# A change to a kernel

A Trainium2 kernel in Tile. Each change is traced through the code before it is run; then its result is given, and at the end why.

## The inputs

From the reference program:

~~~python
D_MODEL = 1024
BATCH = 1
SEQ = 512
DEPTH = 1
D_MIX = D_MODEL
N_MIXERS = 4
GROUP_W = D_MIX // N_MIXERS
HEAD_DIM = 64
N_HEADS_G = GROUP_W // HEAD_DIM
SSD_STATE = 128
SSD_CONV = 4
SSD_CHUNK = 128
RWKV_DECAY_LORA = 32
RWKV_A_LORA = 32
RWKV_GATE_LORA = 64
RWKV_GN_EPS = 64e-5
GLA_DK = GROUP_W // 2
GLA_HEAD_K = GLA_DK // N_HEADS_G
GLA_GATE_LORA = 16
GLA_GATE_TAU = 16.0
GLA_CHUNK = 64
MLSTM_CONV = 4
MLSTM_CHUNK = 64
N_EXPERTS = 32
TOP_K = 4
D_EXPERT = D_MODEL
SWIGLU_LIMIT = 7.0
SWIGLU_ALPHA = 1.702
EXPERT_BLOCK = 128
PLE_DIM = 256
DEEPNORM_ALPHA = (2 * DEPTH) ** 0.25
DEEPNORM_BETA = (8 * DEPTH) ** -0.25
LN_EPS = 1e-5
NORM_EPS = 1e-5
SSD_SPLITS = (GROUP_W, GROUP_W, SSD_STATE, SSD_STATE, N_HEADS_G)
RWKV_SPLITS = (GROUP_W, GROUP_W, GROUP_W, RWKV_DECAY_LORA, RWKV_A_LORA, RWKV_GATE_LORA)
GLA_SPLITS = (GLA_DK, GLA_DK, GROUP_W, GLA_GATE_LORA, GROUP_W)
MLSTM_SPLITS = (GROUP_W, GROUP_W, GROUP_W, N_HEADS_G, N_HEADS_G, GROUP_W)
~~~

The reference program's inputs, by name, type and shape:

~~~text
x: float32 [1, 512, 1024]
p: float32 [1, 1, 512, 256]
w_in: float32 [1, 1024, 3484]
w_out: float32 [1, 1024, 1024]
ln1_g: float32 [1, 1024]
ln1_b: float32 [1, 1024]
ssd_conv_w: float32 [1, 4, 512]
ssd_conv_b: float32 [1, 512]
ssd_a_log: float32 [1, 4]
ssd_dt_bias: float32 [1, 4]
ssd_d: float32 [1, 4]
ssd_norm_g: float32 [1, 256]
rwkv_mu: float32 [1, 896]
rwkv_w0: float32 [1, 256]
rwkv_w_up: float32 [1, 32, 256]
rwkv_a0: float32 [1, 256]
rwkv_a_up: float32 [1, 32, 256]
rwkv_g_up: float32 [1, 64, 256]
rwkv_k_k: float32 [1, 256]
rwkv_k_a: float32 [1, 256]
rwkv_r_k: float32 [1, 4, 64]
rwkv_ln_g: float32 [1, 256]
rwkv_ln_b: float32 [1, 256]
gla_gate_up: float32 [1, 16, 128]
gla_gate_b: float32 [1, 128]
gla_norm_g: float32 [1, 256]
mlstm_conv_w: float32 [1, 4, 512]
mlstm_conv_b: float32 [1, 512]
mlstm_i_b: float32 [1, 4]
mlstm_f_b: float32 [1, 4]
mlstm_norm_g: float32 [1, 256]
router_w: float32 [1, 1024, 32]
router_b: float32 [1, 32]
exp_w_gu: float32 [1, 32, 1024, 2048]
exp_b_gu: float32 [1, 32, 2048]
exp_w_down: float32 [1, 32, 1024, 1024]
exp_b_down: float32 [1, 32, 1024]
ple_gate_w: float32 [1, 1024, 1024]
ple_proj: float32 [1, 256, 1024]
ln2_g: float32 [1, 1024]
ln2_b: float32 [1, 1024]
~~~

## The kernel

This version passes the check below. Parts that the changes do not touch are left out, as marked.

~~~python
import math
from contextlib import ExitStack
import concourse.bass as bass
import concourse.tile as tile
from concourse import mybir
from concourse._compat import with_exitstack
F32 = mybir.dt.float32
F32R = mybir.dt.float32r
BF = mybir.dt.bfloat16
I32 = mybir.dt.int32
U32 = mybir.dt.uint32
AF = mybir.ActivationFunctionType
ALU = mybir.AluOpType
PSUM = bass.MemoryType.PSUM
DRAM = bass.MemoryType.DRAM
ALPHA = 2.0 ** 0.25
T = 512
D = 1024
E = 32
NT = 4
KT = 8
C0 = math.exp(-0.5)
SLOTS = {"rb": 14, "xh": 8, "wr": 2, "wh": 2, "wl": 2, "zb": 5, "zc": 7, "yy": 2, "rc": 4, "rd": 7, "mc": 6, "md": 4}
BANKS = {"r": 3, "o": 1, "p": 2, "m": 2}
RING2 = 9
BLOCKS = ["lora", "rk0", "rk1", "rr0", "rr1", "rv0", "rv1", "small", "sx0", "sx1", "sB", "sC",
          "mq0", "mq1", "mk0", "mk1", "gq", "gk"]
BI = {n: i for i, n in enumerate(BLOCKS)}
GROUPS = ["sz", "go", "mv", "gv", "mo"]
GI = {n: i for i, n in enumerate(GROUPS)}
PV = {}
def _pv(name, n):
    PV[name] = (sum(w for _, w in PV.values()), n)
for _n, _w in (("mu", 7), ("w0", 2), ("a0", 2), ("kk", 2), ("ka", 2), ("rk", 2), ("lng", 2), ("lnb", 2),
               ("scw", 16), ("scb", 4), ("ggb", 1), ("mcw", 16), ("mcb", 4)):
    _pv(_n, _w)
NPV = sum(w for _, w in PV.values())
@with_exitstack
def tile_hybrid_trunk(ctx: ExitStack, tc: tile.TileContext, A, out, dbg=None):
    nc = tc.nc
    v, s, g, pe, sy = nc.vector, nc.scalar, nc.gpsimd, nc.tensor, nc.sync
    const = ctx.enter_context(tc.tile_pool(name="const", bufs=1))
    dram = ctx.enter_context(tc.tile_pool(name="dram", bufs=1, space=DRAM))
    ident = const.tile([128, 128], F32, name="ident")
    g.memset(ident, 1.0)
    g.affine_select(out=ident, in_=ident, compare_op=ALU.is_equal, fill=0.0, base=0,
                    pattern=[[-1, 128]], channel_multiplier=1)
    ones = const.tile([128, 128], F32, name="ones")
    v.memset(ones, 1.0)
    tri = const.tile([128, 128], F32, name="tri")
    g.affine_select(out=tri, in_=ones, compare_op=ALU.is_ge, fill=0.0, base=0,
                    pattern=[[1, 128]], channel_multiplier=-1)
    x1d = dram.tile([T, D], F32, name="x1d")
    accd = dram.tile([T + 128, D], F32, name="accd")
    ovt = dram.tile([128, E + 2], F32, name="ovt")
    ove = dram.tile([128, 1], I32, name="ove")
    R = {
        "rankm": const.tile([128, NT, E], F32, name="rankm"),
        "aux": const.tile([128, NT, E, 6], BF, name="aux"),
        "cnt": const.tile([128, E], F32, name="cnt"),
        "biasd": dram.tile([96, 3 * D], BF, name="biasd"),
        "sel": const.tile([96, E], BF, name="sel"),
        "iota": const.tile([128, 128], BF, name="iota"),
        "trash": const.tile([128, 1], F32, name="trash"),
    }
    rbp = ctx.enter_context(tc.tile_pool(name="rbp", bufs=1))
    with ExitStack() as mix:
        mixers(tc, nc, A, rbp, dram, mix, ident, ones, tri, x1d, accd, R, dbg)
    if dbg is not None and "acc" not in dbg:
        return
    moe(ctx, tc, nc, A, ident, rbp, R, x1d, accd, ovt, ove, out, dbg)
def _rsqrt(nc, pool, y, x, scale, eps, name):
    v = nc.vector
    z, a = pool.tile(y.shape, F32, name=name + "z"), pool.tile(y.shape, F32, name=name + "a")
    yi = y.bitcast(I32)
    v.tensor_scalar(z, x, scale, eps, op0=ALU.mult, op1=ALU.add)
    v.tensor_scalar(yi, z.bitcast(I32), 1, None, op0=ALU.arith_shift_right)
    v.tensor_scalar(yi, yi, -1.0, 1597463007.0, op0=ALU.mult, op1=ALU.add)
    for _ in range(3):
        v.scalar_tensor_tensor(a, y, -0.5, y, op0=ALU.mult, op1=ALU.mult)
        v.tensor_mul(a, a, z)
        v.scalar_tensor_tensor(y, a, 1.5, y, op0=ALU.add, op1=ALU.mult)
def mixers(tc, nc, A, rbp, dram, mix, ident, ones, tri, x1d, accd, R, dbg):
    v, s, g, pe, sy = nc.vector, nc.scalar, nc.gpsimd, nc.tensor, nc.sync
    mp = mix.enter_context(tc.tile_pool(name="mp", bufs=1))
    wk = mix.enter_context(tc.tile_pool(name="wk", bufs=1))
    pg = mix.enter_context(tc.tile_pool(name="pg", bufs=1, space=PSUM))
    def tl(tag, shape, name, dtype=F32):
        return (rbp if tag == "rb" else wk).tile(shape, dtype, name=name, tag=tag, bufs=SLOTS[tag])
    def ps(tag, name):
        return pg.tile([128, 512], F32, name=name, tag=tag, bufs=BANKS[tag])
    def mm(o, l, r, start=True, stop=True, **kw):
        pe.matmul(o, l, r, start=start, stop=stop, **kw)
    def flat(t):
        return t.rearrange("p a b -> p (a b)")
    W2 = [128, 2, 512]
    def split(src, shape, name, hi="wh", lo="wl", raw="wr"):
        w = tl(raw, shape, name)
        sy.dma_start(w, src)
        wh, wl = tl(hi, shape, name + "h", F32R), tl(lo, shape, name + "l", F32R)
        s.activation(wh, w, AF.Copy)
        v.tensor_sub(wl, w, wh.bitcast(F32))
        return wh, wl
    def wsplit(i):
        return split(A["wA"][i], [128, KT, 128], "w")
    w0 = wsplit(0)
    x2 = [split(A["xT"][:, 2 * h:2 * h + 2], W2, f"x{h}", "xh", "xh", "zb") for h in range(4)]
    xh, xl = [x[0] for x in x2], [x[1] for x in x2]
    pv = mp.tile([128, NPV], F32, name="pv")
    tv = mp.tile([128, 16], F32, name="tv")
    up = mp.tile([128, 256], F32, name="up")
    gup = mp.tile([128, 128], F32, name="gup")
    gv = mp.tile([128, 4, 256], F32, name="gv")
# ... lines 114 to 117 left out
    def P(name, i=0, t=pv):
        o, n = PV[name]
        assert i < n
        return t[:, o + i:o + i + 1]
    omu = mp.tile([128, 7], F32, name="omu")
    v.tensor_scalar(omu, pv[:, 0:7], -1.0, 1.0, op0=ALU.mult, op1=ALU.add)
    pvh = mp.tile([128, NPV], F32, name="pvh")
    v.tensor_scalar(pvh, pv, 0.5, None, op0=ALU.mult)
    H = lambda name, i=0: P(name, i, pvh)
    kb = mp.tile([128, 2], F32, name="kb")
# ... lines 128 to 136 left out
    m64 = mp.tile([128, 2, 64], F32, name="m64")
# ... lines 138 to 143 left out
    mbd = mp.tile([128, 128], F32, name="mbd")
    g.tensor_copy(mbd, tri)
    g.memset(mbd[0:64, 64:128], 0.0)
    def proj(name):
        i = BI[name]
        wh, wl = w0 if i == 0 else wsplit(i)
        p = ps("p", "pj")
        n = 0
        for a, b in ((wh, xh), (wl, xh), (wh, xl)):
            for k in range(KT):
                mm(p, a[:, k], b[k // 2][:, k % 2], start=(n == 0), stop=(n == 3 * KT - 1))
                n += 1
        return p
    def projt(name):
        i = GI[name]
        w = [split(A["wT"][i, h], [128, 4, 256], "w") for h in range(2)]
        for c in range(NT):
            tk = slice(128 * c, 128 * c + 128)
            p = ps("p", "pt")
            n = 0
            for a, b in ((0, xh), (1, xh), (0, xl)):
                for k in range(KT):
                    mm(p[:, 0:256], b[k // 2][:, k % 2, tk], w[k // 4][a][:, k % 4], start=(n == 0), stop=(n == 3 * KT - 1))
                    n += 1
            yield p[:, 0:256]
    Y = {}
    def finish_tm(name, k, i, y, tag, pt="m"):
        if k // 2 not in Y:
            Y[k // 2] = (tl(tag, W2, name + "h", F32R), tl(tag, W2, name + "l", F32R))
# ... lines 173 to 180 left out
        if dbg is not None and name in dbg:
            sy.dma_start(dbg[name][128 * i:128 * i + 128], y)
    def rsqrt(y, x, scale, eps, name):
        _rsqrt(nc, mp, y, x, scale, eps, name)
    def shift_mix(p, i, dst):
        s.activation(dst, p, AF.Copy, scale=omu[:, i:i + 1])
        v.scalar_tensor_tensor(dst[:, 1:], p[:, :511], P("mu", i), dst[:, 1:], op0=ALU.mult, op1=ALU.add)
    HP = [(j, p, slice(64 * p, 64 * p + 64)) for j in range(2) for p in range(2)]
    def rwkv():
# ... lines 190 to 213 left out
        ep, em, eex = tl("rb", W2, "ep"), tl("rb", W2, "em"), sgw
        s.activation(ep, cs, AF.Exp, scale=-C0 / 2)
# ... lines 216 to 231 left out
        AR = [tl("rb", [128, 8, 2, 64], f"AR{j}") for j in range(2)]
        KB = [tl("rb", [128, 8, 2, 64], f"KB{j}") for j in range(2)]
# ... lines 234 to 238 left out
        pend = mp.tile([128, 2, 8, 1], F32, name="pend")
# ... lines 240 to 245 left out
            v.scalar_tensor_tensor(rr_[:, j], rr_[:, j], P("rk", j), kp[:, j], op0=ALU.mult, op1=ALU.mult)
        G = [tl("rb", [128, 2, 4, 2, 64], f"G{i}") for i in range(NT)]
        gd = dram.tile([2, NT, 2, 4, 32, 32], F32, name="gd")
# ... lines 249 to 288 left out
        td = [dram.tile([2, 2, 32, 512], F32, name=f"td{n}") for n in range(2)]
        for t_, src in zip(td, (Tx, Tn)):
            sy.dma_start(t_.rearrange("q d b n -> (q d b) n"), flat(src))
        AQ = tl("rb", [128, 32, 32], "AQ")
# ... lines 293 to 312 left out
        SS = mp.tile([128, 2, 2, 2, 64], F32, name="SS")
        g.memset(SS, 0.0)
        SP = mp.tile([128, 2, 64], F32, name="SP")
        def turned(c):
            tk = slice(64 * c, 64 * c + 64)
            KT_, VU = tl("rd", [128, 256], "KT"), tl("rd", [128, 4, 64], "VU")
            p_ = ps("o", "kT")
            for j in range(2):
                pe.transpose(p_[:, 128 * j:128 * j + 128], KB[j][:, c].rearrange("p a b -> p (a b)"), ident)
                pe.transpose(p_[0:64, 256 + 128 * j:384 + 128 * j], rv_[:, j, tk], ident)
            s.activation(KT_, p_[:, 0:256], AF.Copy)
            s.activation(VU[0:64].rearrange("p a b -> p (a b)"), p_[0:64, 256:512], AF.Copy)
            return KT_, VU
        ahead = turned(0)
        for c in range(8):
            i, cc = c // 2, c % 2
            S0, S1 = SS[:, c % 2], SS[:, (c + 1) % 2]
            KT_, VU = ahead
            if c < 7:
                ahead = turned(c + 1)
            W = tl("rd", [128, 4, 64], "W")
# ... lines 334 to 366 left out
            mu = mp.tile([128, 3, 4], F32, name=f"rmu{i}")
# ... lines 368 to 392 left out
    def conv(name, w, b, i, t=None):
        p = proj(name)
        t, th = t or tl("zc", [128, 512], "c_" + name), tl("rc" if t else "mc", [128, 512], "th")
        s.activation(t, p, AF.Identity, scale=H(w, 4 * i + 3), bias=H(b, i))
        for d in (1, 2, 3):
            v.scalar_tensor_tensor(t[:, d:], p[:, :512 - d], H(w, 4 * i + 3 - d), t[:, d:], op0=ALU.mult, op1=ALU.add)
        s.activation(th, t, AF.Tanh)
        v.scalar_tensor_tensor(t, th, 1.0, t, op0=ALU.add, op1=ALU.mult)
        return t
    Z = {}
    q8 = lambda n: mp.tile([128, NT, 8], F32, name=n)
    q4 = lambda n: mp.tile([128, NT, 4], F32, name=n)
    def bc4(ap):
        return ap[:, None].to_broadcast([128, NT, 4])
    def group(name, fn, tag="zb"):
        t_ = Z[name] = tl(tag, [128, NT, 256], "z_" + name)
        for i, p in enumerate(projt(name)):
            if fn == "value":
                s.activation(t_[:, i], p, AF.Copy)
            else:
                s.activation(t_[:, i], p, AF.Tanh, scale=0.5)
            if fn == "silu":
                v.scalar_tensor_tensor(t_[:, i], t_[:, i], 1.0, p, op0=ALU.add, op1=ALU.mult)
    def small():
# ... lines 417 to 447 left out
        s.activation(ge, p, AF.Abs, bias=P("ggb"))
        s.activation(ge, ge, AF.Exp, scale=-1.0)
        s.activation(ge, ge, AF.Ln, bias=kb[:, 1:2])
# ... lines 451 to 455 left out
        Z["la"], Z["ge"], Z["eq"] = la, ge, eq
    def wide(src, name, tag="mc"):
        t = tl(tag, [128, NT, 4, 32], name)
        g.memset(t, 0.0)
        v.tensor_copy(t[:, :, :, 0], src)
        return t.rearrange("p i h c -> p i (h c)")
    def rows_of(src, name, pt, tag):
        w = wide(src, name + "w", tag)
        p = ps(pt, name)
        for c in range(NT):
            pe.transpose(p[:, 128 * c:128 * c + 128], w[:, c], ident)
        return p
    def cols_of(rows, name, pt):
        p = ps(pt, name)
        for c in range(NT):
            pe.transpose(p[:, 128 * c:128 * c + 128], rows[:, 128 * c:128 * c + 128], ident)
        return p.rearrange("p (i h c) -> p i h c", i=NT, h=4)[:, :, :, 0]
    h64_ = lambda t: t.rearrange("p (h d) -> p h d", d=64)
    def ssd():
        sp = Z["sp"]
        xs, Bf, Cf = Z["xs"], Z["Bf"], Z["Cf"]
        sA, adt = mp.tile([128, 4], F32, name="sA"), q4("adt")
# ... lines 478 to 482 left out
        ac = mp.tile([128, 2, NT, 4], F32, name="ac")
# ... lines 484 to 496 left out
        prev = mp.tile([128, 2, 4, 64], F32, name="prev")
        for c in range(NT):
# ... lines 499 to 540 left out
            sq, sr = tl("md", [128, 256], "sq"), mp.tile([128, 2], F32, name=f"srs{c}")
# ... lines 542 to 545 left out
    def mlstm():
# ... lines 547 to 558 left out
        for i in reversed(range(NT)):
# ... lines 560 to 579 left out
            rd = mp.tile([128, 5, 4], F32, name=f"rd{i}")
# ... lines 581 to 597 left out
    def gla():
# ... lines 599 to 630 left out
        for c in range(NT):
# ... lines 632 to 652 left out
            gr = mp.tile([128, 2, 4], F32, name=f"grs{c}")
# ... lines 654 to 659 left out
    def biases():
        zr = tl("mc", [128, 512], "zr")
        g.memset(zr, 0.0)
        for h in range(2):
            sy.dma_start(accd[T:, 512 * h:512 * h + 512], zr)
        it = tl("md", [128, 128], "it", I32)
        g.iota(it, pattern=[[1, 128]], base=0, channel_multiplier=0)
        v.tensor_copy(R["iota"], it)
        g.iota(it[:, 0:1], pattern=[[1, 1]], base=T, channel_multiplier=1)
        v.tensor_copy(R["trash"], it[:, 0:1])
        for q in range(3):
            v.tensor_copy(R["sel"][32 * q:32 * q + 32], ident[32 * q:32 * q + 32, 32 * q:32 * q + 32])
        for c in range(6):
            cc = slice(512 * c, 512 * c + 512)
            b0, bb = tl("mc", [96, 512], "b0"), tl("md", [96, 512], "bb", BF)
            for q in range(3):
                sy.dma_start(b0[32 * q:32 * q + 32], A["bias"][:, cc])
            s.activation(bb, b0, AF.Copy)
            for n in (64, 32):
                g.tensor_sub(b0[0:n], b0[0:n], bb[0:n])
                s.activation(bb[0:n], b0[0:n], AF.Copy)
            sy.dma_start(R["biasd"][:, cc], bb)
    late = dbg is None or "x1" in dbg or "acc" in dbg
    xt, L = [], {}
    def residual():
        for n in ("ln1_g", "ln1_b"):
            L[n] = tl("zb", [128, D], n)
            sy.dma_start(L[n], A[n].to_broadcast([128, D]))
        L["rw"] = tl("mc", [128, KT, E], "rw")
        sy.dma_start(L["rw"], A["rw"])
        L["rb"] = mp.tile([128, E], F32, name="rb")
        sy.dma_start(L["rb"], A["rb"].to_broadcast([128, E]))
        for i in range(NT):
            xt.append(tl("xh", [128, D], f"xt{i}"))
            sy.dma_start(xt[i], A["xt"][:, i])
            s.activation(xt[i], xt[i], AF.Copy, scale=ALPHA)
    def mixed(i, h, kq, w):
        (wh, wl), (yh, yl) = w, Y[kq]
        tk = slice(128 * i, 128 * i + 128)
        p = ps("p", "mix")
        for kk in range(2):
            mm(p, yh[:, kk, tk], wh[:, kk], start=(kk == 0), stop=False)
            mm(p, yl[:, kk, tk], wh[:, kk], start=False, stop=False)
            mm(p, yh[:, kk, tk], wl[:, kk], start=False, stop=(kk == 1))
        hs = slice(512 * h, 512 * h + 512)
        v.tensor_add(xt[i][:, hs], xt[i][:, hs], p)
    def wout(h, kq, *tags):
        return split(A["wO"][h, kq], [128, 2, 512], "wo", *tags)
    def outproj(kq):
        for h in range(2):
            w = wout(h, kq)
            for i in reversed(range(NT)):
                mixed(i, h, kq, w)
    lgt = tl("md", [128, NT, E], "lgt")
    mx = mp.tile([128, NT, 8], F32, name="mx")
    mi = mp.tile([128, NT, 8], U32, name="mi")
    st = mp.tile([128, NT, 2, 6], F32, name="st")
    ag = mp.tile([128, NT, 2], F32, name="ag")
    rs = mp.tile([128, NT, 2], F32, name="rs")
    def norm1(i):
        for h in range(2):
            mixed(i, h, 3, w3[h])
            v.bn_stats(st[:, i, h], xt[i][:, 512 * h:512 * h + 512])
        v.bn_aggr(ag[:, i], st[:, i].rearrange("p a b -> p (a b)"))
        rsqrt(rs[:, i, 0:1], ag[:, i, 1:2], 1.0, 1e-5, f"ln{i}")
        for h in range(2):
            hs = slice(512 * h, 512 * h + 512)
            v.scalar_tensor_tensor(xt[i][:, hs], xt[i][:, hs], ag[:, i, 0:1], L["ln1_g"][:, hs],
                                   op0=ALU.subtract, op1=ALU.mult)
            v.scalar_tensor_tensor(xt[i][:, hs], xt[i][:, hs], rs[:, i, 0:1], L["ln1_b"][:, hs],
                                   op0=ALU.mult, op1=ALU.add)
    def router(i):
        xT = tl("zb", [128, KT, 128], "xT")
        for h in range(2):
            p = ps("m", "x1T")
            for k in range(4):
                pe.transpose(p[:, 128 * k:128 * k + 128], xt[i][:, 512 * h + 128 * k:512 * h + 128 * k + 128], ident)
            if h:
                v.tensor_copy(flat(xT[:, 4 * h:4 * h + 4]), p)
            else:
                s.activation(flat(xT[:, 4 * h:4 * h + 4]), p, AF.Copy)
        p = ps("m", "lg")
        for k in range(KT):
            mm(p[:, 0:E], xT[:, k], L["rw"][:, k], start=(k == 0), stop=(k == KT - 1))
        v.tensor_add(lgt[:, i], p[:, 0:E], L["rb"])
        v.max(mx[:, i], lgt[:, i])
        v.max_index(mi[:, i], mx[:, i], lgt[:, i])
        sy.dma_start(x1d[128 * i:128 * i + 128], xt[i])
        if dbg is not None and "acc" not in dbg:
            sy.dma_start(dbg["x1"][128 * i:128 * i + 128], xt[i])
        s.activation(xt[i], xt[i], AF.Copy, scale=ALPHA)
        sy.dma_start(accd[128 * i:128 * i + 128], xt[i])
    rwkv()
    v.tensor_scalar(gv[:, 1:4], gv[:, 1:4], 0.5, None, op0=ALU.mult)
# ... lines 754 to 758 left out
    ssd()
    if late:
        biases()
    group("go", "silu")
    for i in range(NT):
        g.tensor_mul(Z["go"][:, i], Z["go"][:, i], gv[:, 2])
    group("gv", "value")
    gla()
    for nm, i in (("mq", 0), ("mk", 2)):
        Z[nm] = tl("rb", W2, nm)
        for j in range(2):
            conv(f"{nm}{j}", "mcw", "mcb", i + j, Z[nm][:, j])
    Z["mv"] = tl("zb", [128, NT, 4, 65], "mv")
    g.memset(Z["mv"][:, :, :, 64:65], 1.0)
    for i, p in enumerate(projt("mv")):
        s.activation(Z["mv"][:, i, :, 0:64], h64_(p), AF.Copy)
    group("mo", "tanh", "rb")
    if late:
        residual()
        for kq in (0, 2, 1):
            outproj(kq)
        w3 = [wout(h, 3, "rb", "rb") for h in range(2)]
    mlstm()
    if not late:
        return
    for i in reversed(range(NT)):
        norm1(i)
        router(i)
    i32f = mp.tile([128, E], F32, name="i32f")
    v.tensor_copy(i32f, R["iota"][:, 0:E])
    mif = mp.tile([128, NT, 8], F32, name="mif")
    v.tensor_copy(mif, mi)
    gt = mp.tile([128, NT, 4], F32, name="gt")
    gs_ = mp.tile([128, NT, 1], F32, name="gsum")
# ... lines 793 to 805 left out
    mskb = mp.tile([128, NT, E], BF, name="mskb")
# ... lines 807 to 818 left out
    v.tensor_copy(R["cnt"], p[:, 128:128 + E])
    rk = R["rankm"]
    v.scalar_tensor_tensor(rk.rearrange("p a b -> p (a b)"), p[:, 0:NT * E], 1.0, msk.rearrange("p a b -> p (a b)"),
                           op0=ALU.add, op1=ALU.mult)
    v.tensor_scalar(rk, rk, -1.0, None, op0=ALU.add)
    v.tensor_tensor(oh, oh, gt[:, :, :, None].to_broadcast([128, NT, 4, E]), op=ALU.mult)
    gw = tl("rd", [128, NT, E], "gw")
    v.tensor_add(gw, oh[:, :, 0], oh[:, :, 1])
    v.tensor_add(gw, gw, oh[:, :, 2])
    v.tensor_add(gw, gw, oh[:, :, 3])
    aux = R["aux"]
    it2 = mp.tile([128, 1], I32, name="it2")
    g.iota(it2, pattern=[[1, 1]], base=0, channel_multiplier=1)
    for i in range(NT):
        g.memset(aux[:, i, :, 0], 128.0 * i)
    g.tensor_copy(aux[:, :, :, 1], it2[:, :, None].to_broadcast([128, NT, E]))
    g.memset(aux[:, :, :, 2], 1.0)
    for i in range(3):
        v.tensor_copy(aux[:, :, :, 3 + i], gw)
        if i < 2:
            v.tensor_sub(gw, gw, aux[:, :, :, 3 + i])
def moe(ctx, tc, nc, A, ident, rbp, R, x1d, accd, ovt, ove, out, dbg):
    v, s, g, pe, sy = nc.vector, nc.scalar, nc.gpsimd, nc.tensor, nc.sync
    hp = ctx.enter_context(tc.tile_pool(name="hp", bufs=3))
    ep = ctx.enter_context(tc.tile_pool(name="ep", bufs=1))
    ring2 = ctx.enter_context(tc.tile_pool(name="ring2", bufs=RING2))
    main = ExitStack()
    wp = main.enter_context(tc.tile_pool(name="wp", bufs=4))
    dp = main.enter_context(tc.tile_pool(name="dp", bufs=2))
    xp = main.enter_context(tc.tile_pool(name="xp", bufs=1))
    pp = ctx.enter_context(tc.tile_pool(name="pp", bufs=2, space=PSUM))
    pd = ctx.enter_context(tc.tile_pool(name="pd", bufs=1, space=PSUM))
    xg = [xp.tile([128, D], F32, name=f"xg{i}") for i in range(2)]
    for i in range(2):
        g.memset(xg[i], 0.0)
    ixg = ep.tile([128, E], I32, name="ixg")
    ixs = ep.tile([128, E], I32, name="ixs")
    gate = ep.tile([128, E], F32, name="gate")
    def dispatch(es):
        n = len(es)
        p = pp.tile([128, 512], F32, name="tr")
        for a, e in enumerate(es):
            pt = dp.tile([128, NT, 128], BF, name="pt")
            for i in range(NT):
                v.tensor_scalar(pt[:, i], R["iota"], R["rankm"][:, i, e:e + 1], None, op0=ALU.is_equal)
            for i in range(NT):
                pe.matmul(p[:, 8 * a:8 * a + 6], pt[:, i], R["aux"][:, i, e], start=(a == 0 and i == 0),
                          stop=(a == n - 1 and i == NT - 1), skip_group_check=True)
        d = dp.tile([128, 8, 8], F32, name="d")
        v.tensor_copy(d[:, :n, 0:6], p[:, 0:8 * n].rearrange("p (a b) -> p a b", b=8)[:, :, 0:6])
        ec = slice(es[0], es[-1] + 1)
        idf, inv = d[:, :n, 6], d[:, :n, 7]
        v.tensor_add(idf, d[:, :n, 0], d[:, :n, 1])
        v.tensor_scalar(inv, d[:, :n, 2], -1.0, 1.0, op0=ALU.mult, op1=ALU.add)
        v.scalar_tensor_tensor(ixg[:, ec], inv, 4096.0, idf, op0=ALU.mult, op1=ALU.add)
        v.scalar_tensor_tensor(ixs[:, ec], inv, R["trash"], idf, op0=ALU.mult, op1=ALU.add)
        v.tensor_add(d[:, :n, 3], d[:, :n, 3], d[:, :n, 4])
        v.tensor_add(gate[:, ec], d[:, :n, 3], d[:, :n, 5])
    bias = ep.tile([96, 3 * D], BF, name="bias")
    sy.dma_start(bias, R["biasd"])
    turn = [0]
    def weights(src, pools=None):
        n = turn[0] % (SLOTS["rb"] + RING2)
        turn[0] += 1
        if n < SLOTS["rb"] and pools is None:
            w = rbp.tile([128, D], F32, name="w", tag="rb", bufs=SLOTS["rb"])
        else:
            w = ring2.tile([128, D], F32, name="w", tag="r2")
        sy.dma_start(w, src)
        hi, lo = (wp.tile([128, D], F32R, name=x) if pools is None else
                  pools[0].tile([128, D], F32R, name=x, tag=pools[1], bufs=pools[2]) for x in ("wh", "wl"))
        s.activation(hi, w, AF.Copy)
        v.tensor_sub(lo, w, hi.bitcast(F32))
        return hi, lo
    def split(src, shape, nm, pool=None):
        hi = (pool or hp).tile(shape, F32R, name=nm + "h")
        lo = (pool or hp).tile(shape, F32R, name=nm + "l")
        s.activation(hi, src, AF.Copy)
        v.tensor_sub(lo, src, hi.bitcast(F32))
        return hi, lo
    def transposed(src, n, nm):
        p = pp.tile([128, 512], F32, name="tr")
        for k in range(n):
            pe.transpose(p[:, 128 * k:128 * k + 128], src[:, 128 * k:128 * k + 128], ident)
        return split(p[:, :128 * n].rearrange("p (k t) -> p k t", t=128), [128, n, 128], nm)
    def gather(e):
        x = xg[e % 2]
        g.indirect_dma_start(out=x, out_offset=None, in_=x1d,
                             in_offset=bass.IndirectOffsetOnAxis(ap=ixg[:, e:e + 1], axis=0),
                             bounds_check=T - 1, oob_is_err=False)
        return [transposed(x[:, 512 * h:512 * h + 512], 4, "x") for h in range(2)]
    def three(p, a, b, stop):
        (ah, al), (bh, bl) = a, b
        pe.matmul(p, ah, bh, start=False, stop=False)
        pe.matmul(p, al, bh, start=False, stop=False)
        pe.matmul(p, ah, bl, start=False, stop=stop)
    def expert(e, xT):
        sel = R["sel"][:, e:e + 1].to_broadcast([96, 128])
        hT = []
        for h in range(2):
            pgl = [pp.tile([128, 512], F32, name=f"gu{i}") for i in range(2)]
            for i in range(2):
                pe.matmul(pgl[i], sel, bias[:, 1024 * h + 512 * i:1024 * h + 512 * i + 512], start=True, stop=False)
            for k in range(KT):
                w = weights(A["we"][e, 8 * h + k])
                x = [t[:, k % 4] for t in xT[k // 4]]
                for i in range(2):
                    three(pgl[i], x, [t[:, 512 * i:512 * i + 512] for t in w], k == KT - 1)
            a = dp.tile([128, 512], F32, name="a")
            b = dp.tile([128, 512], F32, name="b")
            c = dp.tile([128, 512], F32, name="c")
            v.tensor_scalar(a, pgl[0], 7.0, None, op0=ALU.min)
            s.activation(c, a, AF.Sigmoid, scale=1.702)
            v.tensor_scalar(b, pgl[1], 7.0, -7.0, op0=ALU.min, op1=ALU.max)
            v.scalar_tensor_tensor(b, b, 1.0, a, op0=ALU.add, op1=ALU.mult)
            v.tensor_mul(b, b, c)
            hT.append(transposed(b, 4, "h"))
        po = [pd.tile([128, 512], F32, name=f"dn{i}") for i in range(2)]
        for i in range(2):
            pe.matmul(po[i], sel, bias[:, 2048 + 512 * i:2560 + 512 * i], start=True, stop=False)
        for k in range(KT):
            w = weights(A["we"][e, 16 + k])
            x = [t[:, k % 4] for t in hT[k // 4]]
            for i in range(2):
                three(po[i], x, [t[:, 512 * i:512 * i + 512] for t in w], k == KT - 1)
        y = dp.tile([128, D], F32, name="y")
        for i in range(2):
            s.activation(y[:, 512 * i:512 * i + 512], po[i], AF.Copy, scale=gate[:, e:e + 1])
        g.indirect_dma_start(out=accd, out_offset=bass.IndirectOffsetOnAxis(ap=ixs[:, e:e + 1], axis=0),
                             in_=y, in_offset=None, compute_op=ALU.add)
    def blocks():
        fl, pos, M = (ep.tile([128, 3, E], F32, name=n) for n in ("ofl", "opos", "oM"))
        for b in range(3):
            v.tensor_scalar(fl[:, b], R["cnt"], 128.0 * (b + 1), None, op0=ALU.is_gt)
        f2 = lambda t: t.rearrange("p a b -> p (a b)")
        on = ep.tile([128, 3 * E], F32, name="oon")
        v.memset(on, 1.0)
        v.tensor_tensor_scan(f2(pos), on, f2(fl), 0.0, op0=ALU.mult, op1=ALU.add)
        tot = ep.tile([128, 1], I32, name="otot")
        v.tensor_copy(tot, pos[:, 2, E - 1:E])
        v.tensor_scalar(pos, pos, R["trash"], float(T - 1), op0=ALU.subtract, op1=ALU.add)
        v.scalar_tensor_tensor(M, pos, 0.0, fl, op0=ALU.is_equal, op1=ALU.mult)
        tab = ep.tile([128, E + 2], F32, name="otab")
        v.tensor_add(tab[:, 0:E], M[:, 0], M[:, 1])
        v.tensor_add(tab[:, 0:E], tab[:, 0:E], M[:, 2])
        for b in range(3):
            v.tensor_scalar(M[:, b], M[:, b], 128.0 * (b + 1), None, op0=ALU.mult)
        v.tensor_reduce(tab[:, E:E + 1], f2(M), axis=mybir.AxisListType.X, op=ALU.add)
        idx = ep.tile([128, E], F32, name="oidx")
        v.tensor_copy(idx, R["iota"][:, 0:E])
        v.tensor_mul(idx, idx, tab[:, 0:E])
        v.tensor_reduce(tab[:, E + 1:E + 2], idx, axis=mybir.AxisListType.X, op=ALU.add)
        ei = ep.tile([128, 1], I32, name="oei")
        v.tensor_copy(ei, tab[:, E + 1:E + 2])
        sy.dma_start(ovt, tab)
        sy.dma_start(ove, ei)
        row = ep.tile([1, 128], I32, name="orow")
        sy.dma_start(row, ove.rearrange("p o -> o p"))
        return tot, row
    def overflow():
        with tc.tile_pool(name="ov", bufs=1) as ov:
            n = nc.values_load(tot[0:1, 0:1], min_val=0, max_val=16)
            with tc.For_i(0, n, 1) as j:
                e = nc.values_load(row[0:1, bass.ds(j, 1)], engines=[mybir.EngineType.SP], min_val=0, max_val=E - 1)
                tab = ov.tile([128, E + 2], F32, name="tab")
                sy.dma_start(tab, ovt[bass.ds(j, 1)].to_broadcast([128, E + 2]))
                w32 = ov.tile([128, NT, E], F32, name="w32")
                rk = ov.tile([128, NT, 4], F32, name="rk")
                oneh = tab[:, None, 0:E].to_broadcast([128, NT, E])
                v.tensor_tensor(w32, R["rankm"], oneh, op=ALU.mult)
                v.tensor_reduce(rk[:, :, 0], w32, axis=mybir.AxisListType.X, op=ALU.add)
                v.tensor_scalar(rk[:, :, 0], rk[:, :, 0], tab[:, E:E + 1], None, op0=ALU.subtract)
                for q in range(3):
                    v.tensor_tensor(w32, R["aux"][:, :, :, 3 + q], oneh, op=ALU.mult)
                    v.tensor_reduce(rk[:, :, 1 + q], w32, axis=mybir.AxisListType.X, op=ALU.add)
                ax = ov.tile([128, NT, 6], BF, name="ax")
                v.tensor_copy(ax[:, :, 0:3], R["aux"][:, :, 0, 0:3])
                v.tensor_copy(ax[:, :, 3:6], rk[:, :, 1:4])
                pt = ov.tile([128, NT, 128], BF, name="pt")
                p = pp.tile([128, 512], F32, name="tr")
                for i in range(NT):
                    v.tensor_scalar(pt[:, i], R["iota"], rk[:, i, 0:1], None, op0=ALU.is_equal)
                    pe.matmul(p[:, 0:6], pt[:, i], ax[:, i], start=(i == 0), stop=(i == NT - 1))
                d = ov.tile([128, 8], F32, name="d")
                gi_, si_ = (ov.tile([128, 1], I32, name=m) for m in ("gi", "si"))
                v.tensor_copy(d[:, 0:6], p[:, 0:6])
                v.tensor_add(d[:, 6:7], d[:, 0:1], d[:, 1:2])
                v.tensor_scalar(d[:, 7:8], d[:, 2:3], -1.0, 1.0, op0=ALU.mult, op1=ALU.add)
                v.scalar_tensor_tensor(gi_, d[:, 7:8], 4096.0, d[:, 6:7], op0=ALU.mult, op1=ALU.add)
                v.scalar_tensor_tensor(si_, d[:, 7:8], R["trash"], d[:, 6:7], op0=ALU.mult, op1=ALU.add)
                v.tensor_add(d[:, 3:4], d[:, 3:4], d[:, 4:5])
                v.tensor_add(d[:, 3:4], d[:, 3:4], d[:, 5:6])
                x = ov.tile([128, D], F32, name="x")
                g.memset(x, 0.0)
                g.indirect_dma_start(out=x, out_offset=None, in_=x1d,
                                     in_offset=bass.IndirectOffsetOnAxis(ap=gi_, axis=0),
                                     bounds_check=T - 1, oob_is_err=False)
                def turned(src, n, name):
                    t = ov.tile([128, n, 128], F32, name=name)
                    for h in range(n // 4):
                        p = pp.tile([128, 512], F32, name="tr")
                        for k in range(4):
                            pe.transpose(p[:, 128 * k:128 * k + 128], src[:, 512 * h + 128 * k:512 * h + 128 * k + 128],
                                         ident)
                        v.tensor_copy(t[:, 4 * h:4 * h + 4].rearrange("p a b -> p (a b)"), p)
                    return t
                def product(ps, xT, u, o):
                    for k in range(KT):
                        wt = ov.tile([128, D], F32, name="wt", bufs=4)
                        sy.dma_start(wt[:, None], A["we"][bass.ds(e, 1), u + k].rearrange("o p n -> p o n"))
                        for i in range(2):
                            pe.matmul(ps[i], xT[:, k], wt[:, 512 * i:512 * i + 512], start=(k == 0), stop=(k == KT - 1))
                    bb = ov.tile([128, 2, 512], F32, name="bb")
                    sy.dma_start(bb.rearrange("p a b -> p (a b)"), A["bias"][bass.ds(e, 1), o:o + D].to_broadcast([128, D]))
                    for i in range(2):
                        v.tensor_add(bb[:, i], bb[:, i], ps[i])
                    return bb
                xT = turned(x, KT, "xT")
                act = ov.tile([128, D], F32, name="act")
                for h in range(2):
                    ps = [pp.tile([128, 512], F32, name=f"gu{i}") for i in range(2)]
                    gl = product(ps, xT, 8 * h, D * h)
                    a, b = gl[:, 0], gl[:, 1]
                    hs_ = act[:, 512 * h:512 * h + 512]
                    v.tensor_scalar(a, a, 7.0, None, op0=ALU.min)
                    s.activation(hs_, a, AF.Sigmoid, scale=1.702)
                    v.tensor_scalar(b, b, 7.0, -7.0, op0=ALU.min, op1=ALU.max)
                    v.scalar_tensor_tensor(b, b, 1.0, a, op0=ALU.add, op1=ALU.mult)
                    v.tensor_mul(hs_, hs_, b)
                hT = turned(act, KT, "hT")
                ps = [pd.tile([128, 512], F32, name=f"dn{i}") for i in range(2)]
                y = product(ps, hT, 16, 2 * D)
                y = y.rearrange("p a b -> p (a b)")
                v.tensor_scalar(y, y, d[:, 3:4], None, op0=ALU.mult)
                g.indirect_dma_start(out=accd, out_offset=bass.IndirectOffsetOnAxis(ap=si_, axis=0),
                                     in_=y, in_offset=None, compute_op=ALU.add)
    groups = [[0], [1]] + [list(range(a, min(a + 6, E))) for a in range(2, E, 6)]
    gi = {grp[0]: grp for grp in groups}
    dispatch(gi[0])
    xT = gather(0)
    dispatch(gi[1])
    dispatch(gi[2])
    tot, row = blocks()
    for e in range(E):
        nxt = gather(e + 1) if e + 1 < E else None
        if e + 3 in gi and e + 3 > 2:
            dispatch(gi[e + 3])
        expert(e, xT)
        xT = nxt
    main.close()
    tp = ctx.enter_context(tc.tile_pool(name="tp", bufs=1))
    ppt = [tp.tile([128, D], F32, name=f"pp{i}") for i in range(NT)]
    l2 = [tp.tile([128, D], F32, name=n) for n in ("l2g", "l2b")]
    for t_, n in zip(l2, ("ln2_g", "ln2_b")):
        sy.dma_start(t_, A[n].to_broadcast([128, D]))
    first, rest = (rbp, "rb", SLOTS["rb"]), (ring2, "r2", RING2)
    pT = weights(A["pT"], first)
    pw = [weights(A["pproj"][k], first) for k in range(2)]
    wg = [weights(A["pgw"][k], first if k < SLOTS["rb"] // 2 - 3 else rest) for k in range(KT)]
    for i in range(NT):
        tk = slice(128 * i, 128 * i + 128)
        for h in range(2):
            p = pp.tile([128, 512], F32, name=f"gu{h}")
            n = slice(512 * h, 512 * h + 512)
            for k in range(2):
                (ph, pl), (wh, wl) = [t[:, 512 * k + 128 * i:512 * k + 128 * i + 128] for t in pT], [t[:, n] for t in pw[k]]
                pe.matmul(p, ph, wh, start=(k == 0), stop=False)
                pe.matmul(p, pl, wh, start=False, stop=False)
                pe.matmul(p, ph, wl, start=False, stop=(k == 1))
            s.activation(ppt[i][:, n], p, AF.Copy)
    overflow()
    tl = ctx.enter_context(tc.tile_pool(name="tl", bufs=1))
    hs = []
    for i in range(NT):
        hs.append(tl.tile([128, D], F32, name=f"h{i}"))
        sy.dma_start(hs[i], accd[128 * i:128 * i + 128])
        if dbg is not None and "acc" in dbg:
            sy.dma_start(dbg["acc"][128 * i:128 * i + 128], hs[i])
    for i in range(NT):
        hT = [transposed(hs[i][:, 512 * h:512 * h + 512], 4, "x") for h in range(2)]
        st = tl.tile([128, 2, 6], F32, name="st", bufs=2)
        for h in range(2):
            p = pp.tile([128, 512], F32, name=f"gu{h}")
# ... lines 1102 to 1107 left out
            a = tl.tile([128, 512], F32, name="sg", bufs=2)
# ... lines 1109 to 1112 left out
        ag = tl.tile([128, 4], F32, name="ag", bufs=2)
# ... lines 1114 to 1120 left out
_INS = ['x', 'p', 'w_in', 'w_out', 'ln1_g', 'ln1_b', 'ssd_conv_w', 'ssd_conv_b', 'ssd_a_log', 'ssd_dt_bias', 'ssd_d',
# ... lines 1122 to 1125 left out
_OUTS = [((1, 512, 1024), 'float32')]
# ... lines 1127 to 1178 left out
def kernel(**inputs):
# ... lines 1180 to 1185 left out
    arrays, A = {}, {}
    for name, a in _lay_out({n: inputs[n] for n in _INS}).items():
        arrays[f"in_{name}_dram"] = a
        A[name] = nc.dram_tensor(f"in_{name}_dram", a.shape, _mybir.dt.from_np(a.dtype), kind="ExternalInput").ap()
    outs = []
    for i, (shape, dtype) in enumerate(_OUTS):
        dt = _mybir.dt.from_np(_np.dtype(dtype))
        outs.append(nc.dram_tensor(f"out_{i}_dram", shape, dt, kind="ExternalOutput").ap())
# ... lines 1194 to 1198 left out
~~~

## The check

Each version is built for the chip and then run in the instruction-level simulator with its race detector on. The run must end, and the outputs must be finite and agree with the reference within bounds. A version can fail by a data race, a semaphore race, a deadlock, NaN or inf, wrong values, a read of memory that it has not written, or a refusal by the build. The simulator fills memory that was never written with NaN and refuses most reads of bytes that still belong to an earlier tile. Tile gives a tile its slot at its first write; tiles of one tag take their slots in the order in which the code first writes them, while other ready work may be reordered; a deadlock over slots is found when the kernel is built. The race detector takes semaphore waits and drains, with what follows from them, as order. Queue order serves between TensorE's matmuls and transposes, except in the row-tile case below; on another engine it does not order a compute instruction's write after an earlier compute instruction's read, whatever the distance. It also counts as data races, when nothing orders them, two engines on one PSUM bank and 32-partition quadrant, reads included; two matmuls from different row tiles of one tiling mode into one bank and quadrant; and two Pool instructions in which different Q7 cores both read or both write the same 16 partitions, the cores being counted from each operand's start partition. A wait on an engine's compute instruction covers its earlier compute instructions. Most reads of SBUF or PSUM bytes last written under another tensor's name are refused, padding included.

## Change 1, to the kernel above

~~~diff
--- before.py
+++ after.py
@@ -20,9 +20,10 @@
 NT = 4
 KT = 8
 C0 = math.exp(-0.5)
-SLOTS = {"rb": 14, "xh": 8, "wr": 2, "wh": 2, "wl": 2, "zb": 5, "zc": 7, "yy": 2, "rc": 4, "rd": 7, "mc": 6, "md": 4}
+SLOTS = {"rb": 14, "xh": 8, "wr": 2, "wh": 2, "wl": 2, "zb": 4, "zc": 7, "yy": 2, "rc": 4, "rd": 6, "mc": 6, "md": 4}
 BANKS = {"r": 3, "o": 1, "p": 2, "m": 2}
-RING2 = 9
+RING2 = 6
+EMPTY = 4096.0
 BLOCKS = ["lora", "rk0", "rk1", "rr0", "rr1", "rv0", "rv1", "small", "sx0", "sx1", "sB", "sC",
           "mq0", "mq1", "mk0", "mk1", "gq", "gk"]
 BI = {n: i for i, n in enumerate(BLOCKS)}
@@ -56,16 +57,16 @@
     ove = dram.tile([128, 1], I32, name="ove")
     R = {
         "rankm": const.tile([128, NT, E], F32, name="rankm"),
-        "aux": const.tile([128, NT, E, 6], BF, name="aux"),
+        "aux": const.tile([128, NT, E, 5], BF, name="aux"),
         "cnt": const.tile([128, E], F32, name="cnt"),
         "biasd": dram.tile([96, 3 * D], BF, name="biasd"),
         "sel": const.tile([96, E], BF, name="sel"),
         "iota": const.tile([128, 128], BF, name="iota"),
         "trash": const.tile([128, 1], F32, name="trash"),
     }
-    rbp = ctx.enter_context(tc.tile_pool(name="rbp", bufs=1))
+    rbp = ctx.enter_context(tc.tile_pool(name="rbp", bufs=1, side="right"))
     with ExitStack() as mix:
-        mixers(tc, nc, A, rbp, dram, mix, ident, ones, tri, x1d, accd, R, dbg)
+        mixers(tc, nc, A, rbp, dram, mix, ctx, ident, ones, tri, x1d, accd, R, dbg)
     if dbg is not None and "acc" not in dbg:
         return
     moe(ctx, tc, nc, A, ident, rbp, R, x1d, accd, ovt, ove, out, dbg)
@@ -80,13 +81,15 @@
         v.scalar_tensor_tensor(a, y, -0.5, y, op0=ALU.mult, op1=ALU.mult)
         v.tensor_mul(a, a, z)
         v.scalar_tensor_tensor(y, a, 1.5, y, op0=ALU.add, op1=ALU.mult)
-def mixers(tc, nc, A, rbp, dram, mix, ident, ones, tri, x1d, accd, R, dbg):
+def mixers(tc, nc, A, rbp, dram, mix, ctx, ident, ones, tri, x1d, accd, R, dbg):
     v, s, g, pe, sy = nc.vector, nc.scalar, nc.gpsimd, nc.tensor, nc.sync
     mp = mix.enter_context(tc.tile_pool(name="mp", bufs=1))
     wk = mix.enter_context(tc.tile_pool(name="wk", bufs=1))
+    early = ExitStack()
+    wz = early.enter_context(tc.tile_pool(name="wz", bufs=1, side="right"))
     pg = mix.enter_context(tc.tile_pool(name="pg", bufs=1, space=PSUM))
     def tl(tag, shape, name, dtype=F32):
-        return (rbp if tag == "rb" else wk).tile(shape, dtype, name=name, tag=tag, bufs=SLOTS[tag])
+        return {"rb": rbp, "zb": wz, "zc": wz}.get(tag, wk).tile(shape, dtype, name=name, tag=tag, bufs=SLOTS[tag])
     def ps(tag, name):
         return pg.tile([128, 512], F32, name=name, tag=tag, bufs=BANKS[tag])
     def mm(o, l, r, start=True, stop=True, **kw):
@@ -683,7 +686,7 @@
     xt, L = [], {}
     def residual():
         for n in ("ln1_g", "ln1_b"):
-            L[n] = tl("zb", [128, D], n)
+            L[n] = tl("xh", [128, D], n)
             sy.dma_start(L[n], A[n].to_broadcast([128, D]))
         L["rw"] = tl("mc", [128, KT, E], "rw")
         sy.dma_start(L["rw"], A["rw"])
@@ -729,7 +732,7 @@
             v.scalar_tensor_tensor(xt[i][:, hs], xt[i][:, hs], rs[:, i, 0:1], L["ln1_b"][:, hs],
                                    op0=ALU.mult, op1=ALU.add)
     def router(i):
-        xT = tl("zb", [128, KT, 128], "xT")
+        xT = tl("wh", [128, KT, 128], "xT")
         for h in range(2):
             p = ps("m", "x1T")
             for k in range(4):
@@ -764,11 +767,16 @@
         g.tensor_mul(Z["go"][:, i], Z["go"][:, i], gv[:, 2])
     group("gv", "value")
     gla()
+    early.close()
+    R["bias"] = ctx.enter_context(tc.tile_pool(name="bp", bufs=1, side="right")).tile([96, 3 * D], BF, name="bias")
+    R["ring2"] = ctx.enter_context(tc.tile_pool(name="ring2", bufs=RING2, side="right"))
+    if late:
+        sy.dma_start(R["bias"], R["biasd"])
     for nm, i in (("mq", 0), ("mk", 2)):
         Z[nm] = tl("rb", W2, nm)
         for j in range(2):
             conv(f"{nm}{j}", "mcw", "mcb", i + j, Z[nm][:, j])
-    Z["mv"] = tl("zb", [128, NT, 4, 65], "mv")
+    Z["mv"] = mp.tile([128, NT, 4, 65], F32, name="mv")
     g.memset(Z["mv"][:, :, :, 64:65], 1.0)
     for i, p in enumerate(projt("mv")):
         s.activation(Z["mv"][:, i, :, 0:64], h64_(p), AF.Copy)
@@ -830,20 +838,18 @@
     it2 = mp.tile([128, 1], I32, name="it2")
     g.iota(it2, pattern=[[1, 1]], base=0, channel_multiplier=1)
     for i in range(NT):
-        g.memset(aux[:, i, :, 0], 128.0 * i)
+        g.memset(aux[:, i, :, 0], 128.0 * i - EMPTY)
     g.tensor_copy(aux[:, :, :, 1], it2[:, :, None].to_broadcast([128, NT, E]))
-    g.memset(aux[:, :, :, 2], 1.0)
     for i in range(3):
-        v.tensor_copy(aux[:, :, :, 3 + i], gw)
+        v.tensor_copy(aux[:, :, :, 2 + i], gw)
         if i < 2:
-            v.tensor_sub(gw, gw, aux[:, :, :, 3 + i])
+            v.tensor_sub(gw, gw, aux[:, :, :, 2 + i])
 def moe(ctx, tc, nc, A, ident, rbp, R, x1d, accd, ovt, ove, out, dbg):
     v, s, g, pe, sy = nc.vector, nc.scalar, nc.gpsimd, nc.tensor, nc.sync
+    ring2, bias = R["ring2"], R["bias"]
+    ep = ctx.enter_context(tc.tile_pool(name="ep", bufs=1))
     hp = ctx.enter_context(tc.tile_pool(name="hp", bufs=3))
-    ep = ctx.enter_context(tc.tile_pool(name="ep", bufs=1))
-    ring2 = ctx.enter_context(tc.tile_pool(name="ring2", bufs=RING2))
     main = ExitStack()
-    wp = main.enter_context(tc.tile_pool(name="wp", bufs=4))
     dp = main.enter_context(tc.tile_pool(name="dp", bufs=2))
     xp = main.enter_context(tc.tile_pool(name="xp", bufs=1))
     pp = ctx.enter_context(tc.tile_pool(name="pp", bufs=2, space=PSUM))
@@ -854,28 +860,26 @@
     ixg = ep.tile([128, E], I32, name="ixg")
     ixs = ep.tile([128, E], I32, name="ixs")
     gate = ep.tile([128, E], F32, name="gate")
-    def dispatch(es):
+    def dispatch(es, pool=None):
         n = len(es)
         p = pp.tile([128, 512], F32, name="tr")
         for a, e in enumerate(es):
-            pt = dp.tile([128, NT, 128], BF, name="pt")
+            pt = (pool or dp).tile([128, NT, 128], BF, name="pt")
             for i in range(NT):
                 v.tensor_scalar(pt[:, i], R["iota"], R["rankm"][:, i, e:e + 1], None, op0=ALU.is_equal)
             for i in range(NT):
-                pe.matmul(p[:, 8 * a:8 * a + 6], pt[:, i], R["aux"][:, i, e], start=(a == 0 and i == 0),
+                pe.matmul(p[:, 8 * a:8 * a + 5], pt[:, i], R["aux"][:, i, e], start=(a == 0 and i == 0),
                           stop=(a == n - 1 and i == NT - 1), skip_group_check=True)
-        d = dp.tile([128, 8, 8], F32, name="d")
-        v.tensor_copy(d[:, :n, 0:6], p[:, 0:8 * n].rearrange("p (a b) -> p a b", b=8)[:, :, 0:6])
+        d = (pool or dp).tile([128, 8, 8], F32, name="d")
+        v.tensor_copy(d[:, :n, 0:5], p[:, 0:8 * n].rearrange("p (a b) -> p a b", b=8)[:, :, 0:5])
         ec = slice(es[0], es[-1] + 1)
-        idf, inv = d[:, :n, 6], d[:, :n, 7]
-        v.tensor_add(idf, d[:, :n, 0], d[:, :n, 1])
-        v.tensor_scalar(inv, d[:, :n, 2], -1.0, 1.0, op0=ALU.mult, op1=ALU.add)
-        v.scalar_tensor_tensor(ixg[:, ec], inv, 4096.0, idf, op0=ALU.mult, op1=ALU.add)
-        v.scalar_tensor_tensor(ixs[:, ec], inv, R["trash"], idf, op0=ALU.mult, op1=ALU.add)
-        v.tensor_add(d[:, :n, 3], d[:, :n, 3], d[:, :n, 4])
-        v.tensor_add(gate[:, ec], d[:, :n, 3], d[:, :n, 5])
-    bias = ep.tile([96, 3 * D], BF, name="bias")
-    sy.dma_start(bias, R["biasd"])
+        v.scalar_tensor_tensor(ixg[:, ec], d[:, :n, 0], EMPTY, d[:, :n, 1], op0=ALU.add, op1=ALU.add)
+        return d, n, ec
+    def dispatched(d, n, ec):
+        v.scalar_tensor_tensor(d[:, :n, 5], d[:, :n, 0], EMPTY, d[:, :n, 1], op0=ALU.add, op1=ALU.add)
+        v.tensor_scalar(ixs[:, ec], d[:, :n, 5], R["trash"], None, op0=ALU.min)
+        v.tensor_add(d[:, :n, 2], d[:, :n, 2], d[:, :n, 3])
+        v.tensor_add(gate[:, ec], d[:, :n, 2], d[:, :n, 4])
     turn = [0]
     def weights(src, pools=None):
         n = turn[0] % (SLOTS["rb"] + RING2)
@@ -883,7 +887,7 @@
         if n < SLOTS["rb"] and pools is None:
             w = rbp.tile([128, D], F32, name="w", tag="rb", bufs=SLOTS["rb"])
         else:
-            w = ring2.tile([128, D], F32, name="w", tag="r2")
+            w = ring2.tile([128, D], F32, name="w", tag="r2", bufs=RING2)
         sy.dma_start(w, src)
         hi, lo = (wp.tile([128, D], F32R, name=x) if pools is None else
                   pools[0].tile([128, D], F32R, name=x, tag=pools[1], bufs=pools[2]) for x in ("wh", "wl"))
@@ -901,12 +905,12 @@
         for k in range(n):
             pe.transpose(p[:, 128 * k:128 * k + 128], src[:, 128 * k:128 * k + 128], ident)
         return split(p[:, :128 * n].rearrange("p (k t) -> p k t", t=128), [128, n, 128], nm)
-    def gather(e):
-        x = xg[e % 2]
-        g.indirect_dma_start(out=x, out_offset=None, in_=x1d,
+    def load(e):
+        g.indirect_dma_start(out=xg[e % 2], out_offset=None, in_=x1d,
                              in_offset=bass.IndirectOffsetOnAxis(ap=ixg[:, e:e + 1], axis=0),
                              bounds_check=T - 1, oob_is_err=False)
-        return [transposed(x[:, 512 * h:512 * h + 512], 4, "x") for h in range(2)]
+    def turned(e):
+        return [transposed(xg[e % 2][:, 512 * h:512 * h + 512], 4, "x") for h in range(2)]
     def three(p, a, b, stop):
         (ah, al), (bh, bl) = a, b
         pe.matmul(p, ah, bh, start=False, stop=False)
@@ -989,31 +993,30 @@
                 v.tensor_reduce(rk[:, :, 0], w32, axis=mybir.AxisListType.X, op=ALU.add)
                 v.tensor_scalar(rk[:, :, 0], rk[:, :, 0], tab[:, E:E + 1], None, op0=ALU.subtract)
                 for q in range(3):
-                    v.tensor_tensor(w32, R["aux"][:, :, :, 3 + q], oneh, op=ALU.mult)
+                    v.tensor_tensor(w32, R["aux"][:, :, :, 2 + q], oneh, op=ALU.mult)
                     v.tensor_reduce(rk[:, :, 1 + q], w32, axis=mybir.AxisListType.X, op=ALU.add)
-                ax = ov.tile([128, NT, 6], BF, name="ax")
-                v.tensor_copy(ax[:, :, 0:3], R["aux"][:, :, 0, 0:3])
-                v.tensor_copy(ax[:, :, 3:6], rk[:, :, 1:4])
+                ax = ov.tile([128, NT, 5], BF, name="ax")
+                v.tensor_copy(ax[:, :, 0:2], R["aux"][:, :, 0, 0:2])
+                v.tensor_copy(ax[:, :, 2:5], rk[:, :, 1:4])
                 pt = ov.tile([128, NT, 128], BF, name="pt")
                 p = pp.tile([128, 512], F32, name="tr")
                 for i in range(NT):
                     v.tensor_scalar(pt[:, i], R["iota"], rk[:, i, 0:1], None, op0=ALU.is_equal)
-                    pe.matmul(p[:, 0:6], pt[:, i], ax[:, i], start=(i == 0), stop=(i == NT - 1))
+                    pe.matmul(p[:, 0:5], pt[:, i], ax[:, i], start=(i == 0), stop=(i == NT - 1))
                 d = ov.tile([128, 8], F32, name="d")
                 gi_, si_ = (ov.tile([128, 1], I32, name=m) for m in ("gi", "si"))
-                v.tensor_copy(d[:, 0:6], p[:, 0:6])
-                v.tensor_add(d[:, 6:7], d[:, 0:1], d[:, 1:2])
-                v.tensor_scalar(d[:, 7:8], d[:, 2:3], -1.0, 1.0, op0=ALU.mult, op1=ALU.add)
-                v.scalar_tensor_tensor(gi_, d[:, 7:8], 4096.0, d[:, 6:7], op0=ALU.mult, op1=ALU.add)
-                v.scalar_tensor_tensor(si_, d[:, 7:8], R["trash"], d[:, 6:7], op0=ALU.mult, op1=ALU.add)
+                v.tensor_copy(d[:, 0:5], p[:, 0:5])
+                v.scalar_tensor_tensor(d[:, 5:6], d[:, 0:1], EMPTY, d[:, 1:2], op0=ALU.add, op1=ALU.add)
+                v.tensor_copy(gi_, d[:, 5:6])
+                v.tensor_scalar(si_, d[:, 5:6], R["trash"], None, op0=ALU.min)
+                v.tensor_add(d[:, 3:4], d[:, 2:3], d[:, 3:4])
                 v.tensor_add(d[:, 3:4], d[:, 3:4], d[:, 4:5])
-                v.tensor_add(d[:, 3:4], d[:, 3:4], d[:, 5:6])
                 x = ov.tile([128, D], F32, name="x")
                 g.memset(x, 0.0)
                 g.indirect_dma_start(out=x, out_offset=None, in_=x1d,
                                      in_offset=bass.IndirectOffsetOnAxis(ap=gi_, axis=0),
                                      bounds_check=T - 1, oob_is_err=False)
-                def turned(src, n, name):
+                def turn_(src, n, name):
                     t = ov.tile([128, n, 128], F32, name=name)
                     for h in range(n // 4):
                         p = pp.tile([128, 512], F32, name="tr")
@@ -1033,7 +1036,7 @@
                     for i in range(2):
                         v.tensor_add(bb[:, i], bb[:, i], ps[i])
                     return bb
-                xT = turned(x, KT, "xT")
+                xT = turn_(x, KT, "xT")
                 act = ov.tile([128, D], F32, name="act")
                 for h in range(2):
                     ps = [pp.tile([128, 512], F32, name=f"gu{i}") for i in range(2)]
@@ -1045,7 +1048,7 @@
                     v.tensor_scalar(b, b, 7.0, -7.0, op0=ALU.min, op1=ALU.max)
                     v.scalar_tensor_tensor(b, b, 1.0, a, op0=ALU.add, op1=ALU.mult)
                     v.tensor_mul(hs_, hs_, b)
-                hT = turned(act, KT, "hT")
+                hT = turn_(act, KT, "hT")
                 ps = [pd.tile([128, 512], F32, name=f"dn{i}") for i in range(2)]
                 y = product(ps, hT, 16, 2 * D)
                 y = y.rearrange("p a b -> p (a b)")
@@ -1054,15 +1057,21 @@
                                      in_=y, in_offset=None, compute_op=ALU.add)
     groups = [[0], [1]] + [list(range(a, min(a + 6, E))) for a in range(2, E, 6)]
     gi = {grp[0]: grp for grp in groups}
-    dispatch(gi[0])
-    xT = gather(0)
-    dispatch(gi[1])
-    dispatch(gi[2])
+    with tc.tile_pool(name="d0", bufs=1) as d0:
+        s0 = dispatch(gi[0], d0)
+        load(0)
+        dispatched(*s0)
+    wp = main.enter_context(tc.tile_pool(name="wp", bufs=4))
+    xT = turned(0)
+    dispatched(*dispatch(gi[1]))
+    dispatched(*dispatch(gi[2]))
     tot, row = blocks()
     for e in range(E):
-        nxt = gather(e + 1) if e + 1 < E else None
+        if e + 1 < E:
+            load(e + 1)
+            nxt = turned(e + 1)
         if e + 3 in gi and e + 3 > 2:
-            dispatch(gi[e + 3])
+            dispatched(*dispatch(gi[e + 3]))
         expert(e, xT)
         xT = nxt
     main.close()
~~~

### Trace

1. The diff, in order.
- Constants: `zb` 5→4, `rd` 7→6, `RING2` 9→6, new `EMPTY`.
- `aux` goes from 6 to 5 columns; `rbp` moves to side right.
- `mixers` gains `ctx` and the pool `wz` (tags `zb`, `zc`), side right, closed by `early.close()`.
- `ln1_g` and `ln1_b` move to tag `xh`, the router's `xT` to `wh`, `mv` to `mp`.
- After `gla()`: pools `bp` and `ring2` open, and `R["bias"]` is loaded from `R["biasd"]`.
- The `aux` encoding folds the "valid" column into column 0.
- `moe`: `wp` opens later, `dispatch` splits in two, `gather` becomes `load` plus `turned`, and `d0` holds the first dispatch.
- `weights` passes `bufs=RING2`; overflow columns are renumbered and its helper becomes `turn_`.

2. Encoding: do empty and occupied slots give the right rows? Column 0 is `128.0 * i - EMPTY`: -4096, -3968, -3840, -3712. These are -32 to -29 times 128, exact in bf16. Column 1 is 0 to 127, also exact. Token 300 has i=2 and partition 44: -3840+4096+44 = 300. An empty slot sums to 0, so `ixg` is 4096, above `bounds_check=T - 1`, and the load skips it. For `ixs`, min(300, 512+p) is 300 and min(4096, 512+p) is 512+p, the trash row. Values are correct.

3. Does every column of `d` have a writer? The copy fills 0:5; `dispatched` writes column 5 before its min, then adds 3 into 2 and adds 4 into the gate. The matmuls write `8*a` to `8*a+4` and only those are read. One `start` clears the bank's bits, and later columns, finding theirs clear, overwrite, as the Trainium skill's PSUM page states. Overflow reads `aux` columns 2+q and 0:2, and places them in `ax` 2:5 and 0:2. Its gate is d2+d3, then +d4, held in column 3, which `d[:, 3:4]` later reads. Nothing stale is read.

4. Does closing `wz` after `gla()` cut off a later user? Later printed allocations include `mq`/`mk` in `rb`, `mv` in `mp`, `mo` in `rb`, `ln1_*` in `xh`, `xT` in `wh`. `conv` is called with `t` given, so `t or tl("zc", ...)` never takes `zc`, and its `th` uses `rc`. `finish_tm` tags and mlstm's own tags are partly left out, so nothing is concluded from them. On the printed lines no `zb` or `zc` tile outlives the close.

5. `xh` slots: eight tiles `xh`/`xl` fill all eight. The last reader of the x tiles is `projt("mo")`, before `residual()`; then, on the printed lines, two `ln1` tiles and four `xt` need six. `wh` has two slots of 4096 bytes; `outproj` is finished issuing before `router`, and `w3` uses `rb` for its hi and lo. The router's `xT` is F32 with 8*128*4 = 4096 bytes. It fits.

6. Bias: is `R["bias"]` read before it is written? `biases()` runs under `late` and writes `biasd` in six column pieces before the DMA is issued; Tile orders the read after those writes. `moe` reads `bias` only after that.

7. Space in the mixers: the right side held `zb` 4*4096 plus `zc` 7*2048 = 30720 (if `zc` is 2 KiB per slot, as `c_` tiles are), and then `bp` 6144 plus `ring2` 6*4096 = 30720. The same height. The left gains 4160 for `mv` and loses a slot of `rd`; the old `zb` slot was sized by `mv` at 4160, five of them. Net usage falls. In `moe`, `ring2` is three slots smaller. No space fault.

8. `wp` opens after `d0` closes, and `weights` looks it up only when called, in `expert`. `main` stacks dp, xp, wp, so its close is in order. `xT = turned(0)` follows `load(0)`; `nxt` is assigned for every e below 31, and after e=31 the stale `nxt` is not used.

9. `RING2` at 6: who depends on its size? In the expert loop `weights` takes n modulo 20: 14 from `rb`, 6 from `r2`, each raw tile freed after its `tensor_sub`. That loop flows.

10. The tail also uses this ring: `first, rest = (rbp, "rb", SLOTS["rb"]), (ring2, "r2", RING2)`. With `pools` given, the raw `w` always comes from `ring2`, tag `r2`, and hi and lo come from the named pool. In `first`: `pT` 2 tiles, `pw` 4, `wg` for k < 14//2-3 = 4, so 8. That is 14 of 14 `rb` slots. For k = 4, 5, 6, 7, `rest` puts hi and lo in `r2`: eight tiles.

11. Are those eight held together? `wg` is a list built whole before the loop over `i`; its readers sit in the last token loop, in lines partly left out (1102 to 1107), traced after all of `wg`. Each of four token tiles needs the full contraction over KT = 8, so a `wg` tile is not free until the last token tile. With 9 slots the count was 8 held plus 1 raw: exactly enough.

12. With 6 slots, by hand. k=4: raw, hi4, lo4, raw freed; 2 held. k=5: raw, hi5, lo5, raw freed; 4 held. k=6: raw6 takes the fifth slot, hi6 the sixth. lo6 gets its slot at its first write, `v.tensor_sub(lo, w, hi.bitcast(F32))`. No slot is free: raw6 is released only after that very subtraction, hi6 is read by it, and hi4 to lo5 wait for the final loop's matmuls, which need k=6 and k=7 too. That is a closed cycle, on every schedule, since tiles of one tag are first written in code order.

13. Could the earlier pools relieve it? `main.close()` frees `wp`, not `ring2`; `rb` is full by step 10. Nothing breaks the cycle.

14. Weighing: encoding, bias load, pool sides and moved tags close on printed lines. The tail needs nine `r2` slots and has six; it is independent of timing and is found when the kernel is built. The forecast is a deadlock over slots of `r2`. The residual doubt is the unseen tail lines and the exact space total.

Verdict before the run: it deadlocks (chance of passing: 4 in 100).

### Result

The version deadlocked.

~~~text
DeadlockException: Deadlock detected!
Tile wl_15816 (needed by I-15818, InstTensorTensor from kernel.py::895) is waiting for a slot of tag 'r2' of pool 'ring2' (bufs=6); all of that tag's slots are held by w_15813, wh_15803, wh_15809, wh_15815, wl_15804, wl_15810.
Tile xh_16351 (needed by I-16353, InstActivation from kernel.py::900) is waiting for a slot of tag 'xh' (without tag= or offset=, a tile's tag is its name) of pool 'hp' (bufs=3); all of that tag's slots are held by xh_16149, xh_16250, xh_16342.
Tile gu0_16356 (needed by I-16357, InstMatmult from kernel.py::1114) is waiting for a slot of tag 'gu0' (without tag= or offset=, a tile's tag is its name) of pool 'pp' (bufs=2); all of that tag's slots are held by gu0_16154, gu0_16255.
Tile gu1_16386 (needed by I-16387, InstMatmult from kernel.py::1114) is waiting for a slot of tag 'gu1' (without tag= or offset=, a tile's tag is its name) of pool 'pp' (bufs=2); all of that tag's slots are held by gu1_16184, gu1_16285.
Tile tr_16447 (needed by I-16448, InstMatmult from kernel.py::906) is waiting for a slot of tag 'tr' (without tag= or offset=, a tile's tag is its name) of pool 'pp' (bufs=2); all of that tag's slots are held by tr_16346, tr_16438.
If the tiles on a line above must be live at the same time, raise bufs= for their tag or give some of them another tag.
  line 1203, in kernel: with _tile.TileContext(nc, schedule_with_timeline_sim=True) as tc:
~~~

## Trying a fix

Steps 10 to 12 found it: `wl_15816` is `lo` of `k=6`, `w_15813` its raw tile, and five `wh`/`wl` tiles fill `bufs=6`. The repair can move held pairs elsewhere; `rb` frees six slots once the `ppt` loop has used `pT` and `pw`, costing no space.

~~~diff
--- before.py
+++ after.py
@@ -1084,5 +1084,4 @@
     pT = weights(A["pT"], first)
     pw = [weights(A["pproj"][k], first) for k in range(2)]
-    wg = [weights(A["pgw"][k], first if k < SLOTS["rb"] // 2 - 3 else rest) for k in range(KT)]
     for i in range(NT):
         tk = slice(128 * i, 128 * i + 128)
@@ -1096,4 +1095,5 @@
                 pe.matmul(p, ph, wl, start=False, stop=(k == 1))
             s.activation(ppt[i][:, n], p, AF.Copy)
+    wg = [weights(A["pgw"][k], first if k < SLOTS["rb"] // 2 else rest) for k in range(KT)]
     overflow()
     tl = ctx.enter_context(tc.tile_pool(name="tl", bufs=1))
~~~

With `wg` built after the `ppt` loop, seven pairs take the 14 `rb` slots: eight were free and six come back from `pT` and `pw`. Only `k=7` holds two slots of `r2`, beside raw tiles, so at most six are never exceeded. No pool grows. What remains is a second fault hidden by the deadlock, such as the space total, a race or a left-out user of `wz`. Chance of passing: 80 in 100.

The patched version passed the check.

The run confirms that building `wg` after the `ppt` loop, with the pairs for k below 7 in `rb`, ends the slot cycle, and that nothing hidden behind it fails the check; it says nothing of a chip, where the patched version was not run. The patch cures the fault and keeps `RING2 = 6`. It gives up preparing the pairs for k = 4 to 6 before the readers of `pT` and `pw` finish. Raising `RING2` to 9 would give the tail its nine slots again, but undoes that cut, and no run shows that it fits beside the pools of the changed kernel.

## Why change 1 failed

A tile keeps its slot until its last reader is done, and a tile that is still to be written cannot take that slot before then. The code's order of writes and the build's message show both. Before the change `RING2 = 9` protected the tail: eight held tiles of `wg` plus one raw tile fitted exactly.

On a chip. The build stops while the instructions are being ordered, so no program exists and nothing reaches a chip.

The trace in hindsight. Step 12 decided it, resting on the counts of steps 10 and 11; its holders match the message. Step 13's "`rb` is full by step 10" holds only until the `ppt` loop has used `pT` and `pw`: six of those slots then come free, which the failing version could not use, since `rest` sent k = 4 to 7 to `r2`, and which the patched version does use. Two steps claim more than the printed lines show. In step 5, "The last reader of the x tiles is `projt("mo")`" holds only for the printed lines, mlstm being partly left out. In step 7, "No space fault" was not a formed total; the passing run settles it. Step 11 leaned on left-out lines of the tail; the deadlock bears it out.

To carry over. When a ring's `bufs` is cut, count every user of its tag, including a later phase that keeps tiles in it: all tiles that must be live together have to fit, and so do those of the same ring that are needed only while the last one is made, here a raw tile.
